# A change to a kernel

A Trainium2 kernel in Tile. Each change is traced through the code before it is run; then its result is given, and at the end why.

## The reference

~~~python
import numpy as np
def setup_inputs():
    batch, n_heads, seq_t, seq_s, channels = 8, 12, 512, 512, 64
    return {
        "x": np.random.randn(batch, n_heads, seq_t, channels).astype(np.float32),
        "y": np.random.randn(batch, n_heads, seq_s, channels).astype(np.float32),
    }
def reference(x: np.ndarray, y: np.ndarray) -> np.ndarray:
    return np.einsum('bhtc,bhsc->bhts', x, y).astype(np.float32)
import numpy as _np_drawn
_drawn = setup_inputs
def setup_inputs():
    _np_drawn.random.seed(105514959)
    return _drawn()
~~~

## The kernel

This version passes the check below.

~~~python
from contextlib import ExitStack
import concourse.bass as bass
import concourse.tile as tile
from concourse import bass_utils, mybir
from concourse._compat import with_exitstack
@with_exitstack
def kernel_body(
    ctx: ExitStack,
    tc: tile.TileContext,
    x: bass.AP,
    y: bass.AP,
    out: bass.AP,
):
    nc = tc.nc
    B, H, T, C = x.shape
    _, _, S, _ = y.shape
    P = 128
    G = 16
    Q = P // G
    R = T // Q
    NG = B * H // G
    NH = 2 * NG
    V = G // 4
    K = 8
    E = R // K
    D = 32
    SLOTS = 5
    fp32 = mybir.dt.float32
    bf16 = mybir.dt.bfloat16
    u32 = mybir.dt.uint32
    COPY = mybir.ActivationFunctionType.Copy
    assert C == 2 * D and S == T and R == 2 * D and Q * V == D
    xv = x.rearrange("b h t c -> (b h t c)").rearrange("(g p n) -> g p n", p=P, n=R * C)
    yv = y.rearrange("b h t c -> (b h t c)").rearrange("(g p n) -> g p n", p=P, n=R * C)
    ov = out.rearrange("b h t s -> (b h t s)").rearrange(
        "(o u h q n) -> o h q u n", u=2, h=V, q=Q * E, n=K * S
    )
    const = ctx.enter_context(tc.tile_pool(name="const", bufs=1))
    kept = ctx.enter_context(tc.tile_pool(name="kept", bufs=NG - 1))
    slots = ctx.enter_context(tc.tile_pool(name="slots", bufs=SLOTS))
    tpool = ctx.enter_context(tc.tile_pool(name="tpool", bufs=2))
    pmpool = ctx.enter_context(tc.tile_pool(name="pmpsum", bufs=2, space=bass.MemoryType.PSUM))
    loaded, inputs, mixed, made = {}, {}, {}, {}
    zeroed = [const.tile([P, K * E * D], u32, name=f"xb{half}") for half in range(2)]
    in_front = [nc.vector, nc.gpsimd, nc.vector, nc.scalar]
    def copy(engine, dst, src):
        if engine is nc.scalar:
            nc.scalar.activation(dst, src, COPY)
        else:
            engine.tensor_copy(dst, src)
    def slot():
        return slots.tile([P, K * S], fp32, name="slot")
    def load(n):
        loaded[n] = slot()
        nc.sync.dma_start(loaded[n], (yv if n % 2 else xv)[n // 2])
    def compress(n):
        src = loaded.pop(n)
        g = n // 2
        if n % 2 == 0:
            xk = kept.tile([P, R, C], bf16)
            nc.scalar.activation(xk.rearrange("p r c -> p (r c)"), src, COPY)
            inputs[g] = xk
            return
        ys = src.rearrange("p (r c) -> p r c", c=C)
        for half in range(2):
            yb = kept.tile([P, R // 2 * D], u32, name=f"yb{half}", bufs=NG - 1 + half)
            yv2 = yb.bitcast(bf16).rearrange("p (j c w) -> p j w c", j=R // 2, w=2)
            for ch in range(2):
                copy(
                    in_front[2 * half + ch],
                    yv2[ch * 64:(ch + 1) * 64],
                    ys[half * 64:(half + 1) * 64, :, ch * D:(ch + 1) * D].rearrange(
                        "p (j w) c -> p j w c", w=2
                    ),
                )
            mixed[2 * g + half] = yb
    def mix(i, engine, part):
        g, half = divmod(i, 2)
        ch, u = divmod(part, 2)
        lo = half * 64 + u * D
        xv2 = zeroed[half].bitcast(bf16).rearrange("p (k e c u) -> p k e c u", k=K, e=E, u=2)
        copy(
            engine,
            xv2[part * D:(part + 1) * D, :, :, :, u],
            inputs[g][lo:lo + D, :, ch * D:(ch + 1) * D].rearrange("p (e k) c -> p k e c", k=K),
        )
    def transposes(i):
        xb, yb = zeroed[i % 2], mixed.pop(i)
        xT = tpool.tile([P, K * D * E], u32)
        nc.vector.transpose(
            xT.rearrange("p (k r e) -> p k e r", k=K, e=E),
            xb.rearrange("p (k e c) -> p k e c", k=K, e=E),
        )
        yT = tpool.tile([P, D * R // 2], u32)
        nc.vector.transpose(
            yT.rearrange("p (r j) -> p j r", r=D), yb.rearrange("p (j c) -> p j c", c=D)
        )
        made[i] = (xT.bitcast(bf16).rearrange("p (k h m) -> p k h m", k=K, h=V), yT.bitcast(bf16))
    def result(o, otf):
        i, h = divmod(o, V)
        xT, yT = made[i]
        ot = otf.rearrange("p (r s) -> p r s", s=S)
        for k in range(0, K, 4):
            pm = pmpool.tile([P, 4, S], fp32)
            for j in range(4):
                nc.tensor.matmul(
                    pm[:, j, :], xT[:, k + j, h, :], yT[:, h * S:(h + 1) * S], start=True, stop=True
                )
            copy(nc.scalar, ot[:, k:k + 4, :], pm)
        nc.sync.dma_start(ov[i, h], otf)
    def prepare(i):
        if i < NH:
            transposes(i)
        if i + 1 < NH:
            for part in range(4):
                mix(i + 1, nc.vector, part)
    with tc.manual_schedule():
        for g in range(SLOTS):
            load(g)
        for half, engine, part in ((0, nc.vector, 256), (1, nc.gpsimd, 128)):
            for k in range(0, K * E * D, part):
                engine.memset(zeroed[half][:, k:k + part], 0.0)
        front = []
        for n in range(2 * NG):
            if n == 11:
                result(3, slot())
            compress(n)
            mix(n // 4, nc.gpsimd, n % 4)
            if n == 4:
                transposes(0)
            if n < 5:
                load(n + SLOTS)
            elif n in (6, 8):
                load(n // 2 + 7)
            elif n < 10:
                front.append(slot())
            if n > 7 and n < 11:
                result(n - 8, front[n - 8])
            if n == 9:
                transposes(1)
        prepare(2)
        for o in range(V, V * NH):
            result(o, slot())
            if o % V == V - 1:
                prepare(o // V + 2)
_INS = ['x', 'y']
_OUTS = [((8, 12, 512, 512), 'float32')]
def kernel(**inputs):
    import numpy as _np
    import concourse.bacc as _bacc
    import concourse.tile as _tile
    from concourse import mybir as _mybir
    from concourse.bass_utils import run_bass_kernel_spmd as _run
    nc = _bacc.Bacc("TRN2", target_bir_lowering=False, num_devices=1)
    arrays, args = {}, []
    for name in _INS:
        a = _np.ascontiguousarray(inputs[name])
        if a.dtype.kind in "iu":
            a = a.astype(_np.int64)
        arrays[f"in_{name}_dram"] = a
        args.append(nc.dram_tensor(f"in_{name}_dram", a.shape, _mybir.dt.from_np(a.dtype), kind="ExternalInput").ap())
    for i, (shape, dtype) in enumerate(_OUTS):
        dt = _mybir.dt.from_np(_np.dtype(dtype))
        args.append(nc.dram_tensor(f"out_{i}_dram", shape, dt, kind="ExternalOutput").ap())
    with _tile.TileContext(nc) as tc:
        kernel_body(tc, *args)
    r = _run(nc, [arrays], core_ids=[0])
    got = tuple(r.results[0][f"out_{i}_dram"] for i in range(len(_OUTS)))
    return got[0]
~~~

## The check

Each version is built for the chip and then run in the instruction-level simulator with its race detector on. The run must end, and the outputs must be finite and agree with the reference within bounds. A version can fail by a data race, a semaphore race, a deadlock, NaN or inf, wrong values, a read of memory that it has not written, or a refusal by the build. The simulator fills memory that was never written with NaN and refuses most reads of bytes that still belong to an earlier tile. Tile gives a tile its slot at its first write; tiles of one tag take their slots in the order in which the code first writes them, while other ready work may be reordered; a deadlock over slots is found when the kernel is built. The race detector takes semaphore waits and drains, with what follows from them, as order. Queue order serves between TensorE's matmuls and transposes, except in the row-tile case below; on another engine it does not order a compute instruction's write after an earlier compute instruction's read, whatever the distance. It also counts as data races, when nothing orders them, two engines on one PSUM bank and 32-partition quadrant, reads included; two matmuls from different row tiles of one tiling mode into one bank and quadrant; and two Pool instructions in which different Q7 cores both read or both write the same 16 partitions, the cores being counted from each operand's start partition. A wait on an engine's compute instruction covers its earlier compute instructions. Most reads of SBUF or PSUM bytes last written under another tensor's name are refused, padding included.

## Change 1, to the kernel above

~~~diff
--- before.py
+++ after.py
@@ -35,36 +35,84 @@
     ov = out.rearrange("b h t s -> (b h t s)").rearrange(
         "(o u h q n) -> o h q u n", u=2, h=V, q=Q * E, n=K * S
     )
-    const = ctx.enter_context(tc.tile_pool(name="const", bufs=1))
-    kept = ctx.enter_context(tc.tile_pool(name="kept", bufs=NG - 1))
-    slots = ctx.enter_context(tc.tile_pool(name="slots", bufs=SLOTS))
-    tpool = ctx.enter_context(tc.tile_pool(name="tpool", bufs=2))
-    pmpool = ctx.enter_context(tc.tile_pool(name="pmpsum", bufs=2, space=bass.MemoryType.PSUM))
-    loaded, inputs, mixed, made = {}, {}, {}, {}
-    zeroed = [const.tile([P, K * E * D], u32, name=f"xb{half}") for half in range(2)]
-    in_front = [nc.vector, nc.gpsimd, nc.vector, nc.scalar]
-    def copy(engine, dst, src):
-        if engine is nc.scalar:
-            nc.scalar.activation(dst, src, COPY)
-        else:
-            engine.tensor_copy(dst, src)
+    sb = ctx.enter_context(tc.tile_pool(name="sb", bufs=1))
+    ps = ctx.enter_context(tc.tile_pool(name="ps", bufs=1, space=bass.MemoryType.PSUM))
+    slots = [sb.tile([P, K * S], fp32, name=f"slot{i}") for i in range(SLOTS)]
+    xks = [sb.tile([P, R, C], bf16, name=f"xk{i}") for i in range(NG - 1)]
+    ybs = [[sb.tile([P, R // 2 * D], u32, name=f"yb{h}{i}") for i in range(NG - 1 + h)] for h in range(2)]
+    xbs = [sb.tile([P, K * E * D], u32, name=f"xb{half}") for half in range(2)]
+    xTs = [sb.tile([P, K * D * E], u32, name=f"xT{i}") for i in range(2)]
+    yTs = [sb.tile([P, D * R // 2], u32, name=f"yT{i}") for i in range(2)]
+    pms = [ps.tile([P, 4, S], fp32, name=f"pm{i}") for i in range(2)]
+    engines = {"act": nc.scalar, "dve": nc.vector, "pool": nc.gpsimd, "pe": nc.tensor, "sp": nc.sync}
+    sems, ticks, known, snaps, writer, readers = {}, {}, {e: {} for e in engines}, {}, {}, {}
+    def need(name, points):
+        best = {}
+        for p, v in points:
+            if known[name].get(p, 0) < v:
+                best[p] = max(best.get(p, 0), v)
+        for p, v in list(best.items()):
+            if any(snaps[q, w].get(p, 0) >= v for q, w in best.items() if q != p):
+                del best[p]
+        for p, v in best.items():
+            engines[name].wait_ge(sems[p], v)
+            known[name][p] = v
+            for q, w in snaps[p, v].items():
+                known[name][q] = max(known[name].get(q, 0), w)
+    def emit(name, make, reads=(), writes=(), dma=None):
+        points = [writer[r] for r in (*reads, *writes) if r in writer]
+        points += [v for w in writes for v in readers.get(w, ())]
+        points = [v for v in points if dma is not None or v[0] != name]
+        if name == "pool" and name in ticks:
+            points.append((name, ticks[name]))
+        need(name, points)
+        p, step = (name, 1) if dma is None else (f"dma{dma}", 16)
+        if p not in sems:
+            sems[p] = tc.alloc_semaphore(p)
+        make().then_inc(sems[p], step)
+        at = (p, ticks.get(p, 0) + step)
+        ticks[p] = at[1]
+        snaps[at] = {**known[name], p: at[1]}
+        if dma is None:
+            snaps[at][name] = at[1]
+        for r in reads:
+            readers.setdefault(r, []).append(at)
+        for w in writes:
+            writer[w], readers[w] = at, []
+    made_slots, loaded, later = [], {}, []
+    in_front = ["dve", "pool", "dve", "act"]
+    def copy(name, dst, src, reads, writes):
+        emit(
+            name,
+            lambda: nc.scalar.activation(dst, src, COPY)
+            if name == "act"
+            else engines[name].tensor_copy(dst, src),
+            reads,
+            writes,
+        )
     def slot():
-        return slots.tile([P, K * S], fp32, name="slot")
+        made_slots.append(len(made_slots) % SLOTS)
+        return made_slots[-1]
     def load(n):
-        loaded[n] = slot()
-        nc.sync.dma_start(loaded[n], (yv if n % 2 else xv)[n // 2])
+        i = loaded[n] = slot()
+        emit(
+            "sp",
+            lambda: nc.sync.dma_start(slots[i], (yv if n % 2 else xv)[n // 2]),
+            writes=[("slot", i)],
+            dma=i,
+        )
     def compress(n):
-        src = loaded.pop(n)
+        i = loaded.pop(n)
         g = n // 2
         if n % 2 == 0:
-            xk = kept.tile([P, R, C], bf16)
-            nc.scalar.activation(xk.rearrange("p r c -> p (r c)"), src, COPY)
-            inputs[g] = xk
+            xk = g % (NG - 1)
+            dst = xks[xk].rearrange("p r c -> p (r c)")
+            copy("act", dst, slots[i], [("slot", i)], [("xk", xk)])
             return
-        ys = src.rearrange("p (r c) -> p r c", c=C)
+        ys = slots[i].rearrange("p (r c) -> p r c", c=C)
         for half in range(2):
-            yb = kept.tile([P, R // 2 * D], u32, name=f"yb{half}", bufs=NG - 1 + half)
-            yv2 = yb.bitcast(bf16).rearrange("p (j c w) -> p j w c", j=R // 2, w=2)
+            b = g % (NG - 1 + half)
+            yv2 = ybs[half][b].bitcast(bf16).rearrange("p (j c w) -> p j w c", j=R // 2, w=2)
             for ch in range(2):
                 copy(
                     in_front[2 * half + ch],
@@ -72,60 +120,97 @@
                     ys[half * 64:(half + 1) * 64, :, ch * D:(ch + 1) * D].rearrange(
                         "p (j w) c -> p j w c", w=2
                     ),
+                    [("slot", i)],
+                    [("yb", half, b, ch)],
                 )
-            mixed[2 * g + half] = yb
-    def mix(i, engine, part):
+    def mix(i, name, part):
         g, half = divmod(i, 2)
         ch, u = divmod(part, 2)
         lo = half * 64 + u * D
-        xv2 = zeroed[half].bitcast(bf16).rearrange("p (k e c u) -> p k e c u", k=K, e=E, u=2)
+        xk = g % (NG - 1)
+        xv2 = xbs[half].bitcast(bf16).rearrange("p (k e c u) -> p k e c u", k=K, e=E, u=2)
         copy(
-            engine,
+            name,
             xv2[part * D:(part + 1) * D, :, :, :, u],
-            inputs[g][lo:lo + D, :, ch * D:(ch + 1) * D].rearrange("p (e k) c -> p k e c", k=K),
+            xks[xk][lo:lo + D, :, ch * D:(ch + 1) * D].rearrange("p (e k) c -> p k e c", k=K),
+            [("xk", xk)],
+            [("xb", half, part)],
         )
     def transposes(i):
-        xb, yb = zeroed[i % 2], mixed.pop(i)
-        xT = tpool.tile([P, K * D * E], u32)
-        nc.vector.transpose(
-            xT.rearrange("p (k r e) -> p k e r", k=K, e=E),
-            xb.rearrange("p (k e c) -> p k e c", k=K, e=E),
-        )
-        yT = tpool.tile([P, D * R // 2], u32)
-        nc.vector.transpose(
-            yT.rearrange("p (r j) -> p j r", r=D), yb.rearrange("p (j c) -> p j c", c=D)
-        )
-        made[i] = (xT.bitcast(bf16).rearrange("p (k h m) -> p k h m", k=K, h=V), yT.bitcast(bf16))
-    def result(o, otf):
+        g, half = divmod(i, 2)
+        b = g % (NG - 1 + half)
+        emit(
+            "dve",
+            lambda: nc.vector.transpose(
+                xTs[half].rearrange("p (k r e) -> p k e r", k=K, e=E),
+                xbs[half].rearrange("p (k e c) -> p k e c", k=K, e=E),
+            ),
+            [("xb", half, part) for part in range(4)],
+            [("xT", half)],
+        )
+        emit(
+            "dve",
+            lambda: nc.vector.transpose(
+                yTs[half].rearrange("p (r j) -> p j r", r=D),
+                ybs[half][b].rearrange("p (j c) -> p j c", c=D),
+            ),
+            [("yb", half, b, ch) for ch in range(2)],
+            [("yT", half)],
+        )
+    def products(o, k):
         i, h = divmod(o, V)
-        xT, yT = made[i]
-        ot = otf.rearrange("p (r s) -> p r s", s=S)
+        xT = xTs[i % 2].bitcast(bf16).rearrange("p (k h m) -> p k h m", k=K, h=V)
+        yT = yTs[i % 2].bitcast(bf16)
+        for j in range(4):
+            last = nc.tensor.matmul(
+                pms[k // 4][:, j, :], xT[:, k + j, h, :], yT[:, h * S:(h + 1) * S],
+                start=True, stop=True,
+            )
+        return last
+    def store(o, s):
+        i, h = divmod(o, V)
+        name = "act" if o % 3 == 2 else "sp"
+        emit(
+            name,
+            lambda: engines[name].dma_start(ov[i, h], slots[s]),
+            reads=[("slot", s)],
+            dma=s,
+        )
+    def result(o, s):
+        ot = slots[s].rearrange("p (r s) -> p r s", s=S)
         for k in range(0, K, 4):
-            pm = pmpool.tile([P, 4, S], fp32)
-            for j in range(4):
-                nc.tensor.matmul(
-                    pm[:, j, :], xT[:, k + j, h, :], yT[:, h * S:(h + 1) * S], start=True, stop=True
-                )
-            copy(nc.scalar, ot[:, k:k + 4, :], pm)
-        nc.sync.dma_start(ov[i, h], otf)
+            pm = k // 4
+            half = o // V % 2
+            emit("pe", lambda: products(o, k), [("xT", half), ("yT", half)], [("pm", pm)])
+            copy("act", ot[:, k:k + 4, :], pms[pm], [("pm", pm)], [("slot", s)])
+            if k == 0:
+                while later:
+                    store(*later.pop())
+        if o % 3 == 2:
+            later.append((o, s))
+        else:
+            store(o, s)
     def prepare(i):
         if i < NH:
             transposes(i)
         if i + 1 < NH:
             for part in range(4):
-                mix(i + 1, nc.vector, part)
-    with tc.manual_schedule():
+                mix(i + 1, "dve", part)
+    with tc.tile_critical():
         for g in range(SLOTS):
             load(g)
-        for half, engine, part in ((0, nc.vector, 256), (1, nc.gpsimd, 128)):
-            for k in range(0, K * E * D, part):
-                engine.memset(zeroed[half][:, k:k + part], 0.0)
+        for half, name in enumerate(("dve", "pool")):
+            emit(
+                name,
+                lambda: engines[name].memset(xbs[half], 0.0),
+                writes=[("xb", half, part) for part in range(4)],
+            )
         front = []
         for n in range(2 * NG):
             if n == 11:
                 result(3, slot())
             compress(n)
-            mix(n // 4, nc.gpsimd, n % 4)
+            mix(n // 4, "pool", n % 4)
             if n == 4:
                 transposes(0)
             if n < 5:
@@ -143,6 +228,9 @@
             result(o, slot())
             if o % V == V - 1:
                 prepare(o // V + 2)
+        store(*later.pop())
+        for i, name in enumerate(("dve", "pool", "dve", "pe", "act")):
+            need(name, [(f"dma{i}", ticks[f"dma{i}"])])
 _INS = ['x', 'y']
 _OUTS = [((8, 12, 512, 512), 'float32')]
 def kernel(**inputs):
~~~

### Trace

1. The diff, hunk by hunk.
- Hunk 1, buffers: the five pools become `sb` and `ps` with `bufs=1` and fixed tiles: `slot0..4`, `xk0..4`, `yb00..04`, `yb10..15`, `xb0/1`, `xT0/1`, `yT0/1`, `pm0/1`.
- Hunk 1, synchronisation: `need` and `emit` keep one semaphore per engine (step 1) and one per slot, `dma0..4` (step 16). `slot`, `load` and `compress` now use indices.
- Hunk 2: `mix`, `transposes`, `products`, `store` and `result` go through `emit`. Stores with `o % 3 == 2` move to the act queue and are deferred in `later`. `manual_schedule` becomes `tile_critical`. The memsets become one per half.
- Hunk 3: the last deferred store, then a final wait on each `dma{i}`.

2. Space. R = 64, K = 8, E = 8, NG = 6. Bytes per partition: slots 5 × 16384 = 81920; xk 5 × 8192 = 40960; yb 11 × 4096 = 45056; xb 2 × 8192 = 16384; xT 2 × 8192 = 16384; yT 2 × 4096 = 8192. The sum is 208896. The Trainium skill, SBUF — State Buffer, gives about 208 KiB usable, which leaves about 3,900. PSUM: 2 × 8192 = 16384, all 8 banks, each `pms[..][:, j, :]` one bank of 512 fp32. Both fit.

3. What is removed. Inside `tile_critical` the synchronisation is the kernel's own, so the order is what `emit` writes. The filter is `points = [v for v in points if dma is not None or v[0] != name]`. A compute instruction drops every dependency on its own engine. Only pool gets one back: `points.append((name, ticks[name]))`. For pe the check accepts queue order. For act and dve a same-engine dependency holds only if another wait implies it. The bodies of `tile_critical` and `alloc_semaphore` are not printed.

4. Slot sequence from `len(made_slots) % 5`. Loads 0–4 take slots 0–4, loads 5–9 (n = 0..4) slots 0–4. n = 5: `front[0]` = 0. n = 6: load 10 = 1. n = 7: `front[1]` = 2. n = 8: load 11 = 3. n = 9: `front[2]` = 4. `result(3)` takes 0, o = 4 takes 1, o = 7 takes 4, o = 47 is call 59 and takes 4.

5. Ticks up to n = 8.
- act: one copy per `compress(n)`, tick n + 1, so `compress(5)` is 6 and `compress(8)` is 9. The first copy of `result(0)` is 10.
- dve: memset 1, `compress(1)` 2–3, `compress(3)` 4–5, `transposes(0)` 6–7, `compress(5)` 8–9.
- pool: memset 1, mix 2, then 3 and 4 (n = 1), 5 (n = 2), 6 and 7 (n = 3), 8 (n = 4), `compress(5)` 9.

6. First writers. `xb0/1` are written whole by the memsets; pool's first mix waits dve ≥ 1 through `writer`. `yb` gets both `ch` halves in `compress`; `xT`, `yT` come from the transposes; `pm` from matmuls with `start=True`. No pool operand is in PSUM, and the act-queue store is a plain fp32 SBUF to DRAM copy. Every read has a writer under the same name.

7. Loads over a used slot. Load 6 writes slot 1, whose readers are dve 2, 3, pool 3 and act 2. With `dma` set nothing is filtered, so sp waits on all three engines, and `dma1` ≥ 16 is implied by them. This write after read is closed.

8. Is act's write to slot 0 in `result(0)` ordered after act's own read of slot 0? `compress(5)` has `in_front[3]` = act reading `ys[64:128, :, 32:64]` of slot 0 at tick 6. `result(0, front[0])` runs `copy("act", ot[:, 0:4, :], pms[0], ...)`, writing columns 0–2047 on all 128 partitions. That covers rows r = 0..31 of the read, so the bytes overlap.
The points are pe 1, `dma0` 32, dve 8, dve 9, pool 9 and act 6. The filter removes act 6. What the remaining waits carry about act:
- dve 9: waited `dma0` ≥ 32 (load 5, issued after act 1) and pool ≥ 7, which knows act 1.
- pool 9: `xk0` from act 1, and load 5.
- pe 1: waited dve ≥ 7, which knows act 1.
- act's own earlier waits: load 6 (after act 2), load 7 (after act 3), load 8 (after act 4).
The highest act tick reached is 4, below 6. Loads 10 and 11 do wait on act 7 and 9, but act does not wait on load 10 until `compress(10)`. The check states that queue order on this engine does not order a write after an earlier read at any distance. The pair act 6 and act 10 is unordered on every schedule.

9. The same question on dve. `compress(11)` has g = 5, b = 5 % 5 = 0, so dve writes `yb00` partitions 0–63, which dve 7 read in `transposes(0)`. The reader is filtered out. The dve waits since then are loads 5, 7, 9, 11 and pool's mix at n = 7. Sp has waited on dve only up to tick 5 (load 8), and act 9 behind load 11 knows no later tick. A second unordered write after read, later in the program. `mix(3, "dve", ...)` writing `xb1` after `transposes(1)` read it has the same form.

10. Read after write on dve. Dve 2 writes `yb00`, dve 7 reads it; the wait on pool 7 carries only dve 1. The Trainium skill, VectorE: DVE Perf Modes, warns that a same-engine read after write is unsafe without a semaphore and says one intervening op removed the stale read. Four lie between here. It may or may not be reported; the class would be the same.

11. PSUM. Each act copy waits on its pe tick, which is attached to `last`; matmuls complete in program order per the Trainium skill, PSUM — Partial Sum Buffer. The next `products` into the same `pm` waits on the act reader. No other engine touches PSUM, so no bank conflict arises.

12. DMA semaphores. Store 0 waits act 11, which follows `dma0` ≥ 32 through dve 9, and raises `dma0` to 48. `result(3)` on slot 0 waits 48. One DMA is in flight per semaphore, so no wait can be met by another transfer.

13. Deferred stores. `result(2)` on slot 4 is stored after the first copy of `result(3)`, well before o = 7 reuses slot 4. That store keeps its wait on act's own tick because `dma` is set. 47 % 3 = 2, so `later` holds one entry at the final `pop`. Every wait names an instruction emitted earlier in program order, which rules out a cycle.

14. Weighing. Space, operands, first writes, PSUM and DMA counts close. The filter in step 3 leaves same-engine hazards open on act and dve. The first certain one is step 8, act overwriting slot 0 after its own read; step 9 follows, and step 10 is possible earlier. All are data races, so the run is expected to stop with a race report.

Verdict before the run: it fails with a data race (chance of passing: 5 in 100).

### Result

The version failed with a data race.

~~~text
RaceCondition: Single-core race (core 0)
READ(yb00_71) without proper synchronization with prior op WRITE(yb00_71) which is DVE instruction #2, but this READ is only synchronized with DVE instructions through #1.
Prior Instruction I-108 : DVE TensorCopy wait:S[dma1]>=16 out=[dt.bfloat16@yb00_71_set:[[2048, 64], [64, 32], [1, 2], [2, 32]]] in=[dt.float32@slot1_62_set:[[4096, 64], [64, 64], [1, 32]]]  update:S[dve]++1
Current Instruction I-147 : DVE StreamTranspose out=[dt.uint32@yT0_86_set:[[1024, 128], [1, 32], [32, 32]]] in=[dt.uint32@yb00_71_set:[[1024, 128], [1, 1024]]]  update:S[dve]++1
~~~

## Trying a fix

Step 10 found this pair: DVE instruction #2 writes `yb00`, I-147 reads it, and the carried order ends at #1. Step 3 names the filter responsible. A repair can keep own-engine points on dve and act alike, which also orders the writes of steps 8 and 9.

~~~diff
--- before.py
+++ after.py
@@ -63,5 +63,5 @@
         points = [writer[r] for r in (*reads, *writes) if r in writer]
         points += [v for w in writes for v in readers.get(w, ())]
-        points = [v for v in points if dma is not None or v[0] != name]
+        points = [v for v in points if dma is not None or name != "pe" or v[0] != name]
         if name == "pool" and name in ticks:
             points.append((name, ticks[name]))
~~~

The second transpose now waits dve on tick 5, the later writer of `yb00`, which covers #2; act 10 gets act 6 and `compress(11)` gets the read of `yb00`. Pe alone keeps queue order. Each new wait names an earlier instruction of its own queue, so no cycle arises, and no space or tick count changes. What remains is a semaphore or end-of-section fault that the first race hid. Chance of passing: 88 in 100.

The patched version passed the check.

The pass confirms that own-engine waits on act and dve remove the race; the patched version was not run on a chip. The forecast errs in "waits dve on tick 5, the later writer of `yb00`": tick 5 writes `yb11`, and the wait is on dve 2. The patch cures the fault, with one excess: both act copies in `result` write key `("slot", s)`, so the second may wait for the first despite disjoint columns. Keys per `k` would free it.

## Why change 1 failed

The deciding rule comes from the message: a DVE read must be synchronized with an earlier DVE write of the same bytes, and the four instructions between them do not order it. In the original kernel Tile's semaphores covered this pair.

The filter also left `mix(3, "dve", 3)` directly before the transpose reading `xb1`, separated only by a TensorE wait. That read after write has no instruction between.

The trace in hindsight. The verdict before the run was right. Step 3 found the filter, and step 10 named the reported pair with the right count ("carries only dve 1").

Step 14 is false in "The first certain one is step 8": step 10's pair comes first, at n = 4, before `result(0)` at n = 8. The result settles step 10's doubt: the read after write is reported despite four instructions between.

The unordered pairs of steps 8 and 9 recount correctly but were not reached in the failing run. The patched version lacks them, since `readers` points on the same engine are now waited on. Step 3 rested on the unprinted `tile_critical`; the message bears it out.

To carry over. When hand-written semaphores inside `tile_critical` skip same-engine dependencies on VectorE or ScalarE, list each pair of accesses to the same bytes of which at least one is a write. Compute the highest own-engine tick that the waits of that queue, up to and including the later access's, imply. With no drain between, a tick below the earlier access's leaves the pair unordered: a race, reported here for a read after a write with four instructions between.
